# A change to a kernel

A Trainium2 kernel in Tile. Each change is traced through the code before it is run; then its result is given, and at the end why.

## The inputs

From the reference program:

~~~python
D_MODEL = 1024
BATCH = 1
SEQ = 256
DEPTH = 1
GRID_W = 64
CTX_LEN = 256
NA_HEADS = 8
NA_HEAD_DIM = 64
NA_WIDTH = NA_HEADS * NA_HEAD_DIM
NA_KH = 8
NA_KW = 16
DN_HEADS = 8
DN_DK = 64
DN_DV = 64
DN_QK_W = DN_HEADS * DN_DK
DN_WIDTH = DN_HEADS * DN_DV
DN_CONV_W = 2 * DN_QK_W + DN_WIDTH
DN_CHUNK = 64
CONV_K = 3
ROPE_BASE = 10000.0
EPS = 1e-6
PROJ_WIDTH = 4 * NA_WIDTH + DN_CONV_W + DN_WIDTH + 4 * DN_HEADS + 2 * D_MODEL
DEPTH_2 = 2
CHUNK = 64
SGU_GROUPS = 4
SGU_GROUP_DIM = 64
SGU_WIDTH = SGU_GROUPS * SGU_GROUP_DIM
SGU_BLOCK = 128
RET_HEADS = 4
RET_KDIM = 64
RET_VDIM = 64
POOL_WINDOWS = (2, 4, 8, 16)
POOL_GROUP_DIM = 64
POOL_WIDTH = 4 * POOL_GROUP_DIM
MLA_HEADS = 4
MLA_Q_RANK = 256
MLA_KV_RANK = 128
MLA_NOPE_DIM = 64
MLA_ROPE_DIM = 32
MLA_V_DIM = 64
Q_BLOCK = 128
N_BRANCH = 4
BRANCH_WIDTH = 256
D_FF = 2816
PLE_DIM = 256
ALPHA = (2 * DEPTH_2) ** 0.25
BETA = (8 * DEPTH_2) ** -0.25
LN_EPS = 1e-5
RMS_EPS = 1e-6
GN_EPS = 1e-5
IN_COLS = sum(IN_SIZES)
def setup_inputs(seed=0):
    out = dict(first_inputs(seed))
    for name, value in second_inputs(seed + 1).items():
        if name != "x":
            out[name + "_2"] = value
    return out
def setup_inputs(seed=0):
    import zlib
    import numpy as np
    out = dict(_drawn_inputs(seed))
    spreads = {}
    factors = {'ctx': 4.095,
     'mod_b': 8.0,
     'norm_w': 8.0,
     'na_q_norm': 8.0,
     'na_k_norm': 8.0,
     'na_rpb': 8.0,
     'dn_A_log': 2.939,
     'dn_norm_w': 8.0,
     'sgu_ln_g_2': 8.0,
     'sgu_ln_b_2': 8.0,
     'sgu_b_2': 3.332,
     'pool_scale_2': 5.162,
     'mla_q_norm_2': 8.0,
     'mla_kv_norm_2': 8.0}
    for name, (base, spread) in spreads.items():
        noise = np.random.default_rng([zlib.crc32(name.encode()), seed]).standard_normal(out[name].shape)
        drawn = base * np.exp(spread * noise) if base else spread * noise
        out[name] = jnp.asarray(drawn.astype(out[name].dtype))
    for name, factor in factors.items():
        out[name] = (out[name] * factor).astype(out[name].dtype)
    return out
~~~

## The kernel

This version passes the check below. Parts that the changes do not touch are left out, as marked.

~~~python
from contextlib import ExitStack
import concourse.bass as bass
import concourse.tile as tile
from concourse import mybir
FP32 = mybir.dt.float32
F32R = mybir.dt.float32r
I32 = mybir.dt.int32
ACT = mybir.ActivationFunctionType
ALU = mybir.AluOpType
AX = mybir.AxisListType
PSUM = bass.MemoryType.PSUM
D = 1024
T = 256
F = 2816
NF = F // 128
ALPHA = 4.0 ** 0.25
# ... lines 17 to 56 left out
COLS = {}
# ... lines 58 to 67 left out
NCOLS = _cols()
# ... lines 69 to 73 left out
class Kernel:
    def __init__(self, tc, ins, out, upto=None):
        self.tc, self.nc, self.i, self.out, self.upto = tc, tc.nc, ins, out, upto
        self.st = ExitStack()
        self.count, self.low = 0, "v"
        self.hold = []
    def pool(self, name, bufs=1, stack=None, **kw):
        return (stack or self.st).enter_context(self.tc.tile_pool(name=name, bufs=bufs, **kw))
    def load(self, key, part=0, parts=1, get=None):
        n = BW // parts
        raw = get()[:, 0:n] if get else self.raw_p.tile([128, n], FP32, tag="raw", name="raw")
        self.nc.sync.dma_start(out=raw, in_=self.i["W"][INDEX[key], :, part * n:(part + 1) * n])
        return raw
    def parts(self, raw, n, room=None):
# ... lines 88 to 90 left out
            h = self.h_p.tile([128, n], F32R, tag="wh", name="wh")
# ... lines 92 to 101 left out
    def block(self, key, part=0, parts=1, room=None):
        return self.parts(self.load(key, part, parts), BW // parts, room)
    def blockv(self, key, pat, **kw):
        h, lo = self.block(key)
        return h.rearrange(pat, **kw), lo.rearrange(pat, **kw)
    def halves(self, key, k, get=None):
        raw = get() if get else None
# ... lines 109 to 113 left out
    def mm3(self, out, a, b, first, last):
        mm = self.nc.tensor.matmul
        mm(out=out, lhsT=a[0], rhs=b[0], start=first, stop=False)
        mm(out=out, lhsT=a[0], rhs=b[1], start=False, stop=False)
        mm(out=out, lhsT=a[1], rhs=b[0], start=False, stop=last)
    def split(self, h, lo, src):
        self.nc.scalar.copy(out=h, in_=src)
        self.nc.vector.tensor_tensor(out=lo, in0=src, in1=h, op=ALU.subtract)
    def col(self, name, n=0):
        o, _ = COLS[name]
        return self.cols[:, o + n:o + n + 1]
    def cols_of(self, name):
        o, w = COLS[name]
        return self.cols[:, o:o + w]
    def bank(self, n=512):
        return self.st_p.tile([128, n], FP32, tag="st", name="ps")
    def pow_(self, out, x, mul, add):
        nc = self.nc
        nc.vector.tensor_scalar(out=out, in0=x, scalar1=mul, scalar2=add, op0=ALU.mult, op1=ALU.add)
        shape = list(out.shape)
        e = self.mhalf[0:shape[0], 0:1]
        if len(shape) == 3:
            e = e.unsqueeze(2)
        nc.gpsimd.tensor_tensor(out=out, in0=out, in1=e.to_broadcast(shape), op=ALU.pow)
    def run(self):
        nc = self.nc
# ... lines 140 to 156 stand in the diff
    def first(self, st):
        nc, I = self.nc, self.i
        acc_p, na_p = self.pool("acc1", 2, st, space=PSUM), self.pool("na1", 2, st, space=PSUM)
        self.raw_p, self.h_p, self.l_p = (self.pool(n, b, st) for n, b in (("raw1", 3), ("wh1", 4), ("wl1", 4)))
        one = self.pool("one1", 1, st)
        early_st = ExitStack()
        early = self.pool("early", 1, early_st, side="right")
        def tag(name, n, bufs, pool=one):
            def get(dt=FP32):
                return pool.tile([128, n], dt, tag=name, bufs=bufs, name=name)
# ... lines 167 to 173 stand in the diff
            return a
        def acc():
            return acc_p.tile([128, 512], FP32, tag="acc", name="acc")
        def nab(n=512):
            return na_p.tile([128, n], FP32, tag="na", name="nab")
        cT = one.tile([128, 8, 2], FP32, name="cT")
        nc.sync.dma_start(out=cT, in_=I["cT"])
        self.load_constants()
        rows = A16().rearrange("p (s d) -> p s d", s=4)
        sc = one.tile([128, 8, 2], FP32, name="sc")
        nc.scalar.activation(out=sc, in_=cT, func=ACT.Tanh, scale=0.5)
        nc.vector.scalar_tensor_tensor(out=sc, in0=sc, scalar=1.0, in1=cT, op0=ALU.add, op1=ALU.mult)
        nc.vector.tensor_scalar(out=sc, in0=sc, scalar1=0.5, scalar2=None, op0=ALU.mult)
        cs = one.tile([128, 8, 4], F32R, name="cs")
        nc.vector.tensor_copy(out=cs[:, :, 0:2], in_=sc)
# ... lines 189 to 196 stand in the diff
                    w = raw()
                    for k in range(2):
                        kk = 2 * kb + k
                        nc.tensor.matmul(out=ps[0:2, :], lhsT=sc[:, kk, :], rhs=w[:, k * 512:k * 512 + 512], start=(kk == 0), stop=(kk == 7))
# ... lines 201 to 207 left out
        def over_rms(n):
            ss = small(1, "ss")
            nc.scalar.activation(out=Q8()[:, 0:1024], in_=rows[:, n, :], func=ACT.Square, accum_out=ss)
# ... lines 211 to 213 left out
        modc = one.tile([128, 2, 8, 2], FP32, name="modc")
        def room():
            for get in (L4, QT4, L4, P4, L4, N4, L4, L4, KT8, NV8, X8, Q8):
# ... lines 217 to 226 left out
        for c in range(4):
# ... lines 228 to 231 left out
            for _ in mod_part(c, ps, lambda: next(blocks)):
                pass
            r = T2()[0:4, :]
            nc.scalar.copy(out=r, in_=ps[0:4, :])
            ps = self.bank()
            for q in range(4):
                nc.tensor.matmul(out=ps[:, 2 * q:2 * q + 2], lhsT=r[:, q * 128:(q + 1) * 128], rhs=sel4, start=True, stop=True)
            dst = modc[:, c // 2, (c % 2) * 4:(c % 2) * 4 + 4, :]
            nc.vector.tensor_tensor(out=dst, in0=ps[:, 0:8].rearrange("p (q s) -> p q s", s=2),
                                    in1=self.cols_of("mod_b")[:, c * 4:c * 4 + 4].unsqueeze(2).to_broadcast([128, 4, 2]), op=ALU.add)
        nc.sync.dma_start(out=rows[:, 2:4, :], in_=I["ctx"].rearrange("(t p) d -> p t d", p=128))
        nc.vector.scalar_tensor_tensor(out=modc[:, 1], in0=modc[:, 1], scalar=1.0,
                                       in1=self.cols_of("norm_w").unsqueeze(2).to_broadcast([128, 8, 2]), op0=ALU.add, op1=ALU.mult)
        o, w = C1["maskf"][0], C1["freq"][0] - C1["rope"][0]
        c1 = one.tile([128, 256 + w], FP32, name="c1")
        nc.sync.dma_start(out=c1[:, 0:256], in_=I["c1"][:, 128:384])
        nc.sync.dma_start(out=c1[:, 256:], in_=I["c1"][:, C1["rope"][0]:C1["freq"][0]])
        cc = {"trif": c1[:, 0:128], "trib": c1[:, 128:256]}
# ... lines 250 to 256 stand in the diff
        nc.sync.dma_start(out=mk[:, 0:256], in_=I["c1"][:, o:o + 256])
        for n in range(2):
# ... lines 259 to 271 stand in the diff
            xh, xl = xT[s]
            for g in range(2):
                for t in range(2):
                    ps = self.bank().rearrange("p (k t) -> p k t", k=4)
                    for k in range(4):
                        nc.tensor.transpose(ps[:, k, :], rows[:, 2 * s + t, (g * 4 + k) * 128:(g * 4 + k + 1) * 128], self.ident)
# ... lines 278 to 285 left out
                    sl = (slice(None), slice(g * 4, g * 4 + 4), slice(t * 128, t * 128 + 128))
                    nc.vector.tensor_copy(out=xh[sl], in_=v)
                    nc.vector.tensor_tensor(out=xl[sl], in0=v, in1=xh[sl], op=ALU.subtract)
        modulated(0, T2)
        def form_a(ps, key, ns=1):
# ... lines 291 to 293 left out
            for s in range(ns):
                for k, w in hv:
                    self.mm3(ps[:, s, :], w, (xT[s][0][:, k, :], xT[s][1][:, k, :]), k == 0, k == 7)
# ... lines 297 to 384 left out
        def l2rows(ps, mul, add, dst, rope_t):
# ... lines 386 to 392 left out
            s2 = rope[:, rope_t, 1].rearrange("p (g a b) -> p g a b", g=2, a=2)
# ... lines 394 to 414 left out
        ps = acc().rearrange("p (s t) -> p s t", s=2)
# ... lines 416 to 419 left out
        nc.scalar.copy(out=baT[0:32], in_=ps[0:32])
        ps = self.bank()
# ... lines 422 to 430 left out
        z, u, s1, s2, q1 = scratch(5)
# ... lines 432 to 453 left out
        ps = self.bank()
# ... lines 455 to 479 left out
        ps = self.bank()
# ... lines 481 to 698 left out
        st = [[step(d, n) for d in range(2)] for n in range(4)]
# ... lines 700 to 712 left out
        def od_part(d, t, get):
            po, tl = self.bank(), slice(t * 128, (t + 1) * 128)
# ... lines 715 to 728 left out
        for t in range(2):
# ... lines 730 to 734 left out
            nc.vector.tensor_tensor(out=hs(o), in0=hs(o), in1=ss.unsqueeze(2).to_broadcast([128, 8, 64]), op=ALU.mult)
# ... lines 736 to 738 left out
        weights2 = [self.pool(n, b, side="right") for n, b in (("raw2", 3), ("wh2", 4), ("wl2", 4))]
        yacc = X8().rearrange("p (m t) -> p m t", m=8)
        def gates(name, dst, m):
            ps = acc().rearrange("p (e t) -> p e t", e=2)
# ... lines 743 to 745 left out
        def branch(name, mb, u):
            ps = acc().rearrange("p (e t) -> p e t", e=2)
            hv = list(self.halves((name, mb), 4))
            for mm in range(2):
                sl = slice(mm * 128, (mm + 1) * 128)
                for k, w in hv:
                    self.mm3(ps[:, mm, :], (w[0][:, sl], w[1][:, sl]), (u[0][:, k, :], u[1][:, k, :]), k == 0, k == 3)
            return ps
        zd = QT4().rearrange("p (m t) -> p m t", m=4)
        def z_dn():
# ... lines 756 to 773 stand in the diff
        una = NV8(F32R).rearrange("p (a j t) -> p a j t", a=2, j=4)
        una = (una[:, 0], una[:, 1])
        zn = N4().rearrange("p (m t) -> p m t", m=4)
        for m in range(0, 4, 2):
            zm = zn[:, m:m + 2, :]
            z_tiles("z_na", m, zm)
            sl = slice(m, m + 2)
            nc.vector.tensor_tensor(out=zm, in0=zm, in1=oT[:, sl, :], op=ALU.mult)
            self.split(una[0][:, sl, :], una[1][:, sl, :], zm)
        self.low = "vp"
        g0 = mod_gate(0)
        for m in range(0, 8, 2):
            gates("g_na", yacc[:, m:m + 2, :], m)
            next(g0)
        next(g0)
        g1 = mod_gate(1)
        for mb in range(4):
            ps = branch("o_na", mb, una)
            sl = slice(2 * mb, 2 * mb + 2)
            nc.vector.scalar_tensor_tensor(out=yacc[:, sl, :], in0=yacc[:, sl, :], scalar=1.0, in1=ps, op0=ALU.add, op1=ALU.mult)
            next(g1)
        next(g1)
# ... lines 796 to 802 left out
        udn = Q8(F32R).rearrange("p (a j t) -> p a j t", a=2, j=4)
        udn = (udn[:, 0], udn[:, 1])
        self.split(udn[0], udn[1], odT)
        yb = B16(F32R).rearrange("p (a m t) -> p a m t", a=2, m=8)
        yh, yl = yb[:, 0], yb[:, 1]
        for mb in range(4):
            ps = branch("o_dn", mb, udn)
            sl = slice(2 * mb, 2 * mb + 2)
            a = T2().rearrange("p (e t) -> p e t", e=2)
            nc.vector.scalar_tensor_tensor(out=a, in0=gd[:, sl, :], scalar=1.0, in1=ps, op0=ALU.add, op1=ALU.mult)
# ... lines 813 to 836 stand in the diff
        self.rest = rest = self.pool("rest", 1, st)
        def tag(name, n, bufs):
            pool = two if name in ("XH", "XL", "T2", "U2", "YB") else rest
# ... lines 840 to 846 stand in the diff
        self.sgu = two.tile([128, 128], FP32, name="sgu")
# ... lines 848 to 863 stand in the diff
            acc = self.ffn(2, i, xt)
            if i == 0:
                plr = self.ple(1)
                next(plr)
            xt = self.norm(acc, 0.5, xa, i, 2, last=(i == 1))
            if i == 0:
                plr = next(plr)
    def acc1(self):
# ... lines 872 to 879 stand in the diff
        nc.sync.dma_start(out=pos, in_=self.i["pos"])
        fr = two.tile([128, 48], FP32, name="fr")
        o, w = C1["freq"]
        nc.sync.dma_start(out=fr, in_=self.i["c1"][:, o:o + w])
        pf = two.tile([128, 2], FP32, name="pf")
        nc.vector.tensor_copy(out=pf, in_=pos)
        self.rt = rt = two.tile([128, 304], FP32, name="rt")[:, 0:288].rearrange("p (c t f) -> p c t f", c=3, t=2)
        a, k, m = (self.T2()[:, 0:96].rearrange("p (t f) -> p t f", t=2) for _ in range(3))
        for t in range(2):
            nc.vector.tensor_scalar(out=a[:, t, :], in0=fr, scalar1=pf[:, t:t + 1], scalar2=None, op0=ALU.mult)
        rnd = 12582912.0
        nc.vector.tensor_scalar(out=k, in0=a, scalar1=0.15915494309189535, scalar2=None, op0=ALU.mult)
        nc.vector.tensor_scalar(out=k, in0=k, scalar1=rnd, scalar2=None, op0=ALU.add)
        nc.vector.tensor_scalar(out=k, in0=k, scalar1=-rnd, scalar2=None, op0=ALU.add)
        for c in (6.28125, 0.0019350051879882812, 3.0199159819e-07):
            nc.vector.scalar_tensor_tensor(out=a, in0=k, scalar=-c, in1=a, op0=ALU.mult, op1=ALU.add)
        nc.vector.tensor_scalar(out=a, in0=a, scalar1=3.1415925, scalar2=-3.1415925, op0=ALU.min, op1=ALU.max)
        nc.scalar.activation(out=rt[:, 1], in_=a, func=ACT.Sin)
        nc.vector.tensor_scalar(out=m, in0=a, scalar1=1.5707963, scalar2=-6.2831855, op0=ALU.is_gt, op1=ALU.mult)
        nc.vector.scalar_tensor_tensor(out=a, in0=a, scalar=1.5707964, in1=m, op0=ALU.add, op1=ALU.add)
        nc.vector.tensor_scalar(out=a, in0=a, scalar1=3.1415925, scalar2=-3.1415925, op0=ALU.min, op1=ALU.max)
        nc.scalar.activation(out=rt[:, 0], in_=a, func=ACT.Sin)
        nc.vector.tensor_scalar(out=rt[:, 2], in0=rt[:, 1], scalar1=-1.0, scalar2=None, op0=ALU.mult)
    def rope(self, dst, src, tmp, t, off, half):
        nc = self.nc
        n = src.shape[1]
        tab = lambda c: self.rt[:, c, t, off:off + half].unsqueeze(1)
        nc.vector.tensor_tensor(out=dst, in0=src, in1=tab(0).unsqueeze(1).to_broadcast([128, n, 2, half]), op=ALU.mult)
# ... lines 908 to 931 stand in the diff
            bn = self.small(12, "bn").rearrange("p (c s) -> p c s", c=2)
            for c in range(2):
                s = slice(c * 512, (c + 1) * 512)
                nc.vector.scalar_tensor_tensor(out=r[:, s], in0=acc[t, c], scalar=scale, in1=xa[:, t, s], op0=ALU.mult, op1=ALU.add)
# ... lines 936 to 940 left out
            if last:
                for c in range(2):
                    s = slice(c * 512, (c + 1) * 512)
# ... lines 944 to 947 left out
            for c in range(2):
                s = slice(c * 512, (c + 1) * 512)
                nc.vector.tensor_scalar(out=r[:, s], in0=r[:, s], scalar1=mv[:, 0:1], scalar2=rs, op0=ALU.subtract, op1=ALU.mult)
            for g in range(2):
                ps = self.bank().rearrange("p (k t) -> p k t", k=4)
                for k in range(4):
                    nc.tensor.transpose(ps[:, k, :], r[:, (g * 4 + k) * 128:(g * 4 + k + 1) * 128], self.ident)
                v = self.T2().rearrange("p (k t) -> p k t", k=4)
# ... lines 956 to 964 left out
        for t, r in enumerate(rs_):
            nc.gpsimd.tensor_tensor(out=xa[:, t, :], in0=r, in1=gb[:, 0, :], op=ALU.mult)
            nc.gpsimd.tensor_tensor(out=xa[:, t, :], in0=xa[:, t, :], in1=gb[:, 1, :], op=ALU.add)
            nc.gpsimd.tensor_scalar(out=xa[:, t, :], in0=xa[:, t, :], scalar1=ALPHA, scalar2=None, op0=ALU.mult)
        if j == 2 and not last:
            self.hold = [getattr(ins, "ins", ins), None]
        return xh, xl
    def up(self, ps, key, xt):
        w = self.blockv(key, "p (k c) -> p k c", k=8)
        for k in range(8):
            self.mm3(ps, (w[0][:, k, :], w[1][:, k, :]), (xt[0][:, k, :], xt[1][:, k, :]), k == 0, k == 7)
    def down(self, acc, w, a, first, last, ts=(0, 1), cs=(0, 1)):
        for t in ts:
            for c in cs:
                s, q = slice(c * 512, (c + 1) * 512), slice(t * 128, (t + 1) * 128)
                self.mm3(acc[t, c], (a[0][:, q], a[1][:, q]), (w[0][:, s], w[1][:, s]), first, last)
    def spare(self):
        for _ in range(2):
# ... lines 983 to 986 left out
    def down_tail(self, acc, kept, n, first):
        kept = kept[n:] + kept[:n]
        for cs in ((0,), (1,)):
            for m, (w, a) in enumerate(kept):
# ... lines 991 to 997 stand in the diff
        def down(f):
            if f < NF - TAIL:
                self.down(acc, self.block(("down", j, i, f)), todo[f], f == 0, False)
                return
            w = self.block(("down", j, i, f), room=next(spare, None))
            self.down(acc, w, todo[f], False, f == NF - 1, (0,))
            kept.append((w, todo[f]))
        for f in range(NF):
            ps = self.bank().rearrange("p (a t) -> p a t", a=2)
            for a in range(2):
                self.up(ps[:, a, :], ("up", j, i, f, a), xt)
                if f == 0 and a == 1:
                    self.low = "v"
            s = self.T2().rearrange("p (a t) -> p a t", a=2)
            nc.scalar.activation(out=s[:, 0, :], in_=ps[:, 0, :], func=ACT.Silu)
            nc.vector.tensor_tensor(out=s[:, 1, :], in0=s[:, 0, :], in1=ps[:, 1, :], op=ALU.mult)
            if f < NF - 6:
                g = self.H2(F32R)
            else:
                if f % 2 == 0:
                    more.append(self.YB(F32R))
                g = more[-1][:, f % 2 * 512:f % 2 * 512 + 512]
            g = g.rearrange("p (a t) -> p a t", a=2)
            self.split(g[:, 0, :], g[:, 1, :], s[:, 1, :])
# ... lines 1022 to 1027 stand in the diff
        return acc
    def ple(self, i):
        nc = self.nc
        p = self.U2().rearrange("p (k t) -> p k t", k=2)
        nc.sync.dma_start(out=p, in_=self.i["pT"][i])
        ph = self.M6(F32R)[:, 0:1024].rearrange("p (a k t) -> p a k t", a=2, k=2)
        self.split(ph[:, 0], ph[:, 1], p)
        acc = self.rows_acc()
        for k in range(2):
            self.down(acc, self.block(("ple", i, k)), (ph[:, 0, k, :], ph[:, 1, k, :]), k == 0, k == 1)
        yield
        out = self.PL8().rearrange("p (t d) -> p t d", t=2)
        for t in range(2):
# ... lines 1041 to 1046 stand in the diff
        for k0 in (0, 4):
            w = [self.block(("pg", i, k)) for k in range(k0, k0 + 4)]
            for t in range(2):
                for k in range(k0, k0 + 4):
                    self.down(acc, w[k - k0], (xt[0][:, k, :], xt[1][:, k, :]), k == 0, k == 7, (t,))
        for t in range(2):
            for c in range(2):
                s = slice(c * 512, (c + 1) * 512)
                th = self.T2()
                nc.scalar.activation(out=th, in_=acc[t, c], func=ACT.Tanh, scale=0.5)
                nc.vector.scalar_tensor_tensor(out=th, in0=th, scalar=1.0, in1=plr[:, t, s], op0=ALU.add, op1=ALU.mult)
                nc.vector.scalar_tensor_tensor(out=xa[:, t, s], in0=th, scalar=0.5, in1=xa[:, t, s], op0=ALU.mult, op1=ALU.add)
    def to_T(self, src, n, t, dst, width=128):
        nc = self.nc
        ps = self.bank().rearrange("p (j t) -> p j t", j=4)
        for j in range(n):
            nc.tensor.transpose(ps[0:width, j, :], src[:, j * width:(j + 1) * width], self.ident)
        nc.scalar.copy(out=dst[0:width, :, t * 128:(t + 1) * 128], in_=ps[0:width, 0:n, :])
    def token_mix(self, i, xt, xa):
        nc, I = self.nc, self.i
        def rows(g, width=512, batch=1):
            ps = [self.acc1() for _ in range(2)]
            for k0 in range(0, 4, batch):
                ws = [self.blockv(("win", i, g, k0 + n), "p (k n) -> p k n", k=2) for n in range(batch)]
# ... lines 1071 to 1084 left out
        def put(n, src):
            y = self.YB(F32R).rearrange("p (a k t) -> p a k t", a=2, k=2)
            self.split(y[:, 0], y[:, 1], src)
            ys[n] = (y[:, 0], y[:, 1])
        def latent(ps):
# ... lines 1090 to 1156 left out
            pT = [self.M4().rearrange("p (h q) -> p h q", h=4), self.H2().rearrange("p (h q) -> p h q", h=4)]
            parts = []
            for t, hh in ((0, (0, 1, 2, 3)), (1, (0, 1)), (1, (2, 3))):
# ... lines 1160 to 1168 left out
                p = self.T2().rearrange("p (h k) -> p h k", h=n)
# ... lines 1170 to 1172 left out
                nc.vector.tensor_tensor(out=p, in0=p, in1=sm.unsqueeze(2).to_broadcast([128, n, nk]), op=ALU.mult)
                parts.append((t, hh[0], n, p))
            yield
            for t, h0, n, p in parts:
                pp = self.bank().rearrange("p (c h q) -> p c h q", h=n, q=128)
                for c in range(t + 1):
                    for a in range(n):
                        nc.tensor.transpose(pp[:, c, a, :], p[:, a, c * 128:(c + 1) * 128], self.ident)
                nc.scalar.copy(out=pT[0][:, h0:h0 + n, t * 128:(t + 1) * 128], in_=pp[:, 0])
                if t:
                    nc.scalar.copy(out=pT[1][:, h0:h0 + n, :], in_=pp[:, 1])
            yield
            po = self.bank().rearrange("p (j t) -> p j t", j=2)
            for h in range(4):
                o = po[64 * (h % 2):64 * (h % 2) + 64, h // 2, :]
                sl = slice(h * 64, h * 64 + 64)
                nc.tensor.matmul(out=o, lhsT=mv[:, 0, sl], rhs=pT[0][:, h, :], start=True, stop=False)
                nc.tensor.matmul(out=o[:, 128:256], lhsT=mv[:, 1, sl], rhs=pT[1][:, h, :], start=False, stop=True)
            put(3, po)
# ... lines 1192 to 1198 stand in the diff
                self.rope(v4(part(a, t, 512)), v4(ps[t]), v4(part(a, 2 + t, 512)), t, 0, 32)
            sT = self.M6().rearrange("p (h i) -> p h i", h=4)
            o, w = C2["ret"]
            nc.sync.dma_start(out=sT, in_=I["c2"][:, o:o + w].rearrange("p (h i) -> p h i", h=4))
            ps = yield
            rv, sg = (self.H2().rearrange("p (t c) -> p t c", t=2) for _ in range(2))
            for t in range(2):
                self.to_T(part(a, t, 512), 4, t, qkT)
            for t in range(2):
                nc.scalar.copy(out=rv[:, t, :], in_=ps[t][:, 0:256])
# ... lines 1209 to 1211 left out
            for h in range(4):
                sl, j = slice(64 * (h % 2), 64 * (h % 2) + 64), h // 2
                s = self.bank()
                nc.tensor.matmul(out=s[:, 0:256], lhsT=qkT[sl, 2 + j, 0:128], rhs=qkT[sl, j, :], start=True, stop=True)
# ... lines 1216 to 1222 stand in the diff
                for h in range(4):
                    sl = slice(h * 64, h * 64 + 64)
                    if t == 0:
# ... lines 1226 to 1231 left out
                bc = lambda a: a.unsqueeze(2).to_broadcast([128, 4, 64])
# ... lines 1233 to 1243 left out
            for t, d in enumerate(ds):
                for j in range(2):
                    nc.tensor.transpose(yT[:, j, t * 128:(t + 1) * 128], d[:, 2 * j:2 * j + 2, :].rearrange("p h c -> p (h c)"), self.ident)
            put(1, yT)
            yield
        def gating_pooling(ps):
            vl, pz = (self.H2().rearrange("p (t c) -> p t c", t=2) for _ in range(2))
            r1, r2 = self.R4(), self.R4()
            lg = r1[:, 0:512].rearrange("p (a c) -> p a c", a=2)
            for a in range(2):
                nc.sync.dma_start(out=lg[:, a, :], in_=I["sgu_gb"][i, a].partition_broadcast(128))
            sw = r2[:, 0:512].rearrange("p (g t) -> p g t", g=4)
            nc.sync.dma_start(out=sw, in_=I["sgu_w"][i])
            nc.gpsimd.tensor_tensor(out=sw, in0=sw, in1=self.sgu.unsqueeze(1).to_broadcast([128, 4, 128]), op=ALU.mult)
            sb = r2[0:1, 512:1024]
            nc.sync.dma_start(out=sb, in_=I["sgu_b"][i])
# ... lines 1260 to 1262 left out
            nc.sync.dma_start(out=mat, in_=I["c2"][:, o:o + w].rearrange("p (g t) -> p g t", g=4))
            wp = gb[:, 1536:1664].rearrange("p (j d) -> p j d", j=2)
            nc.sync.dma_start(out=wp, in_=I["pool_w"][i])
            for t in range(2):
                nc.scalar.copy(out=pz[:, t, :], in_=ps[t][:, 256:512])
# ... lines 1268 to 1270 left out
                nc.vector.bn_stats(out=bn, in_=v)
                nc.vector.bn_aggr(out=mv2, in_=bn)
                self.pow_(rs, mv2[:, 1:2], 1.0, 4e-5)
                nc.vector.tensor_scalar(out=v, in0=v, scalar1=mv2[:, 0:1], scalar2=rs, op0=ALU.subtract, op1=ALU.mult)
                nc.gpsimd.tensor_tensor(out=v, in0=v, in1=lg[:, 0, :], op=ALU.mult)
                nc.gpsimd.tensor_tensor(out=v, in0=v, in1=lg[:, 1, :], op=ALU.add)
            yield
            e = self.XH()
            part = lambda n: e[:, n * 512:(n + 1) * 512].rearrange("p (j t) -> p j t", j=2)
            pp = self.bank().rearrange("p (j t) -> p j t", j=2)
            for g in range(4):
                o = pp[64 * (g % 2):64 * (g % 2) + 64, g // 2, :]
                sl = slice(g * 64, g * 64 + 64)
                nc.tensor.matmul(out=o, lhsT=pz[:, 0, sl], rhs=mat[:, g, 0:256], start=True, stop=False)
                nc.tensor.matmul(out=o[:, 128:256], lhsT=pz[:, 1, sl], rhs=mat[:, g, 256:384], start=False, stop=True)
            pl = part(0)
            nc.scalar.copy(out=pl, in_=pp)
            uT = self.H2().rearrange("p (j t) -> p j t", j=2)
            pu = self.acc1().rearrange("p (j t) -> p j t", j=2)
            for j in range(2):
                self.up(pu[:, j, :], ("sgu_u", i, j), xt)
            double_gelu(uT, pu, part(1))
            yield
            pp = [self.bank(512) for _ in range(2)]
            y = part(2)
            for g in range(4):
                sl, j = slice(64 * (g % 2), 64 * (g % 2) + 64), g // 2
                o = pp[j][sl, 0:256]
                nc.tensor.matmul(out=o, lhsT=wp[sl, j, :], rhs=pl[sl, j, :], start=True, stop=True)
            for j in range(2):
                nc.scalar.activation(out=y[:, j, :], in_=pp[j][:, 0:256], func=ACT.Identity, scale=self.cols_of(("ps", i))[:, j:j + 1])
            put(2, y)
# ... lines 1303 to 1315 left out
        def branch(n):
# ... lines 1317 to 1328 left out
            for c in range(2):
                w = self.blockv(("br", i, n, c), "p (k n) -> p k n", k=2)
                for m2 in range(2):
                    m = 4 * c + 2 * m2
                    ps = self.acc1().rearrange("p (a t) -> p a t", a=2)
                    for a in range(2):
                        sl = slice((2 * m2 + a) * 128, (2 * m2 + a + 1) * 128)
                        for k in range(2):
                            self.mm3(ps[:, a, :], (w[0][:, k, sl], w[1][:, k, sl]), (ys[n][0][:, k, :], ys[n][1][:, k, :]), k == 0, k == 1)
# ... lines 1338 to 1342 left out
        def go(*gens):
            for g in gens:
                next(g)
# ... lines 1346 to 1353 left out
        pool = gating_pooling(rows(3))
        go(pool, lat, ret, pool, br[0], lat, ret, br[0], pool, lat, ret, br[0], pool, br[0])
        for n in range(4):
# ... lines 1357 to 1363 stand in the diff
        kept, spare = [], self.spare()
        for k in range(8):
            a, w = (mt[0][:, k, :], mt[1][:, k, :]), self.block(("wo", i, k), room=next(spare, None))
            self.down(acc, w, a, k == 0, k == 7, (0,))
            kept.append((w, a))
        self.down_tail(acc, kept, 5, True)
        return acc
def _consts():
# ... lines 1372 to 1375 left out
    def put(c, table, name, a):
        o, w = table[name]
        c[:, o:o + w] = np.asarray(a).reshape(128, w)
    put(c1, C1, "ident", np.eye(128))
    put(c1, C1, "trif", p[:, None] <= p[None, :])
    put(c1, C1, "trib", p[:, None] >= p[None, :])
    put(c1, C1, "maskf", np.where(p[None, :] >= p[:, None], 0.0, -BIG))
    put(c1, C1, "maskb", np.where(p[None, :] <= p[:, None], 0.0, -BIG))
# ... lines 1384 to 1417 left out
def layout(inp):
# ... lines 1419 to 1421 left out
    w_in = inp["w_in"][0]
# ... lines 1423 to 1427 left out
    def put(key, a):
        a = a.reshape(128, -1)
        W[INDEX[key], :, :a.shape[1]] = a
    def kpc(a, k):
        return a.reshape(k, 128, -1).transpose(1, 0, 2)
    for c in range(6):
        for k in range(4):
            put(("mod", c, k), kpc(inp["mod_w"][0][k * 256:(k + 1) * 256, c * 512:(c + 1) * 512], 2))
    for name in ("dn", "z_dn", "z_na", "g_na", "g_dn"):
        for m in range(sizes[name] // 128):
            put((name, m), kpc(w_in[:, off[name] + m * 128:off[name] + (m + 1) * 128], 8))
    put(("ba",), kpc(w_in[:, off["b"]:off["b"] + 32], 8))
    for name in ("na_k", "na_v", "na_q"):
        for k in range(4):
            put((name, k), kpc(w_in[k * 256:(k + 1) * 256, off[name]:off[name] + 512], 2))
# ... lines 1443 to 1450 stand in the diff
    def pc(name, a):
        o, w = COLS[name]
        cols[:, o:o + w] = np.asarray(a).reshape(128, w)
    pc("norm_w", col(inp["norm_w"][0], 8))
    pc("mod_b", col(inp["mod_b"][0], 24))
    pc("conv", inp["conv_w"][0].reshape(3, 12, 128).transpose(2, 1, 0))
    pc("qn", np.tile(inp["na_q_norm"][0], 2))
    pc("kn", np.tile(inp["na_k_norm"][0], 2))
    pc("dnn", np.tile(inp["dn_norm_w"][0], 2))
    for i in range(2):
        for j in (1, 2, 3):
            pc((f"g{j}", i), col(inp[f"ln{j}_g_2"][i], 8))
            pc((f"b{j}", i), col(inp[f"ln{j}_b_2"][i], 8))
        pc(("ps", i), col(inp["pool_scale_2"][i], 2))
        pc(("mq", i), col(inp["mla_q_norm_2"][i], 2))
        pc(("mkv", i), col(inp["mla_kv_norm_2"][i], 1))
        for j in (1, 2):
            wu, wd = inp[f"ffn{j}_up_2"][i], inp[f"ffn{j}_down_2"][i]
            for f in range(NF):
                for a in range(2):
                    o = a * F + f * 128
                    put(("up", j, i, f, a), kpc(wu[:, o:o + 128], 8))
                put(("down", j, i, f), wd[f * 128:(f + 1) * 128])
        w2 = inp["w_in_2"][i]
        at = lambda lo, hi: w2[:, lo:hi]
        groups = (at(1792, 2208), at(512, 1024), at(1024, 1536), np.concatenate([at(256, 512), at(1536, 1792)], 1))
        for g, w in enumerate(groups):
            w = np.pad(w, ((0, 0), (0, 512 - w.shape[1])))
            for k in range(4):
                put(("win", i, g, k), kpc(w[k * 256:(k + 1) * 256], 2))
        for m in range(2):
            put(("sgu_u", i, m), kpc(at(m * 128, (m + 1) * 128), 8))
        put(("uq", i), kpc(inp["mla_w_uq_2"][i], 2))
        put(("ukv", i), inp["mla_w_ukv_2"][i])
        for n in range(4):
            for m in range(8):
                o = 2208 + n * 1024 + m * 128
                put(("gate", i, n, m), kpc(at(o, o + 128), 8))
            for c in range(2):
                put(("br", i, n, c), kpc(inp["w_branch_2"][i, n][:, c * 512:(c + 1) * 512], 2))
        for k in range(8):
            put(("wo", i, k), inp["w_out_2"][i][k * 128:(k + 1) * 128])
            put(("pg", i, k), inp["w_ple_gate_2"][i][k * 128:(k + 1) * 128])
        for k in range(2):
            put(("ple", i, k), inp["w_ple_2"][i][k * 128:(k + 1) * 128])
    ck = np.arange(64)
    dx = np.clip(ck[None, :] - ck[:, None], -15, 15) + 15
    out = {
        "W": W,
        "cols": cols,
        "x": inp["x"][0],
        "ctx": inp["ctx"][0],
        "cT": np.stack([col(inp["c"][0], 8), col(inp["c_ctx"], 8)], -1),
# ... lines 1504 to 1510 stand in the diff
    out["pT"] = inp["p_2"][:, 0].reshape(2, 256, 2, 128).transpose(0, 3, 2, 1)
    out["sgu_gb"] = np.stack([inp["sgu_ln_g_2"], inp["sgu_ln_b_2"]], 1)
    out["sgu_w"] = inp["sgu_w_2"].transpose(0, 3, 1, 2)
    out["sgu_b"] = inp["sgu_b_2"].reshape(2, 1, 512)
    out["pool_w"] = inp["pool_w_2"].reshape(2, 2, 2, 64, 64).transpose(0, 2, 3, 1, 4).reshape(2, 128, 2, 64)
    out["c1"], out["c2"] = _consts()
    return {k: np.ascontiguousarray(v) for k, v in out.items()}
def kernel(**inputs):
# ... lines 1519 to 1524 left out
    out = nc.dram_tensor("out", (T, D), FP32, kind="ExternalOutput").ap()
# ... lines 1526 to 1528 left out
    return r.results[0]["out"].reshape(1, T, D)
~~~

## The check

Each version is built for the chip and then run in the instruction-level simulator with its race detector on. The run must end, and the outputs must be finite and agree with the reference within bounds. A version can fail by a data race, a semaphore race, a deadlock, NaN or inf, wrong values, a read of memory that it has not written, or a refusal by the build. The simulator fills memory that was never written with NaN and refuses most reads of bytes that still belong to an earlier tile. Tile gives a tile its slot at its first write; tiles of one tag take their slots in the order in which the code first writes them, while other ready work may be reordered; a deadlock over slots is found when the kernel is built. The race detector takes semaphore waits and drains, with what follows from them, as order. Queue order serves between TensorE's matmuls and transposes, except in the row-tile case below; on another engine it does not order a compute instruction's write after an earlier compute instruction's read, whatever the distance. It also counts as data races, when nothing orders them, two engines on one PSUM bank and 32-partition quadrant, reads included; two matmuls from different row tiles of one tiling mode into one bank and quadrant; and two Pool instructions in which different Q7 cores both read or both write the same 16 partitions, the cores being counted from each operand's start partition. A wait on an engine's compute instruction covers its earlier compute instructions. Most reads of SBUF or PSUM bytes last written under another tensor's name are refused, padding included.

## Change 1, to the kernel above

~~~diff
--- before.py
+++ after.py
@@ -140,17 +140,20 @@
         with self.st:
             one = self.one = self.pool("one")
             self.st_p = self.pool("st", 4, space=PSUM)
-            self.cols = one.tile([128, 192], FP32, name="cols")[:, 0:NCOLS]
+            self.cols = one.tile([128, 208], FP32, name="cols")[:, 0:NCOLS]
             self.ident = one.tile([128, 128], FP32, name="ident")
-            self.mhalf = self.pool("edge", side="right").tile([128, 24], FP32, name="mhalf")[:, 0:1]
+            self.identR = one.tile([128, 128], F32R, name="identR")
+            def tag(name):
+                return lambda dt=FP32: one.tile([128, 2048], dt, tag=name, bufs=1, name=name)
+            self.XHa, self.XLa, self.X8 = (tag(n) for n in ("XHa", "XLa", "X8"))
+            self.xt0 = self.new_xt(0)
+            self.mhalf = one.tile([128, 16], FP32, name="mhalf")[:, 0:1]
+            self.ones = self.pool("edge", side="right").tile([128, 24], FP32, name="ones")[:, 0:1]
             nc.vector.memset(self.mhalf, -0.5)
             with ExitStack() as s1:
-                x1 = self.first(s1)
-                if self.upto == "first":
-                    nc.sync.dma_start(out=self.out.rearrange("(t p) d -> p t d", p=128), in_=x1)
-                    return
+                xt = self.first(s1)
             with ExitStack() as s2:
-                self.second(s2, x1)
+                self.second(s2, xt)
     def load_constants(self):
         self.nc.scalar.dma_start(out=self.ident, in_=self.i["c1"][:, 0:128])
         self.nc.scalar.dma_start(out=self.cols, in_=self.i["cols"])
@@ -167,7 +170,7 @@
             return get
         A16, B16, Q8, NV8, L4 = tag("A16", 4096, 1, early), tag("B16", 4096, 1), tag("Q8", 2048, 2), tag("NV8", 2048, 1), tag("L4", 1024, 5)
         Y2, QT4, KT8, N4, QR2 = tag("Y2", 512, 4), tag("QT4", 1024, 1), tag("KT8", 2048, 1, early), tag("N4", 1024, 1), tag("QR2", 512, 2, early)
-        P4, PR, MR, S1, X8 = tag("P4", 1024, 1, early), tag("PR", 256, 2, early), tag("MR", 512, 1), tag("S1", 512, 2, early), tag("X8", 2048, 1, self.one)
+        P4, PR, MR, S1, X8 = tag("P4", 1024, 1, early), tag("PR", 256, 2, early), tag("MR", 512, 1), tag("S1", 512, 2, early), self.X8
         T2, U2, F2 = tag("T2", 512, 3), tag("U2", 512, 2), tag("F2", 512, 2)
         def small(n, name, shape=None):
             a = one.tile([128, n], FP32, tag="sm" + name, bufs=2, name=name)
@@ -189,8 +192,6 @@
         nc.vector.tensor_tensor(out=cs[:, :, 2:4], in0=sc, in1=cs[:, :, 0:2], op=ALU.subtract)
         sel4 = one.tile([4, 2], FP32, name="sel4")
         nc.vector.tensor_tensor(out=sel4, in0=self.ident[0:4, 0:2], in1=self.ident[0:4, 2:4], op=ALU.add)
-        sel3 = one.tile([4, 1], FP32, name="sel3")
-        nc.vector.tensor_tensor(out=sel3, in0=sel4[:, 0:1], in1=self.ident[0:4, 1:2], op=ALU.add)
         def mod_part(c, ps, raw=None):
             for kb in range(4):
                 if c == 3 and kb % 2:
@@ -250,7 +251,7 @@
         for n in ("rope", "namask"):
             a = 256 + C1[n][0] - C1["rope"][0]
             cc[n] = c1[:, a:a + C1[n][1]]
-        identR = one.tile([128, 128], F32R, name="identR")
+        identR = self.identR
         nc.vector.tensor_copy(out=identR, in_=self.ident)
         maskR = []
         mk = T2()
@@ -259,13 +260,13 @@
             m = one.tile([128, 128], F32R, name=f"mask{n}")
             nc.vector.tensor_copy(out=m, in_=mk[:, n * 128:n * 128 + 128])
             maskR.append(m)
-        ones = one.tile([128, 16], FP32, name="ones")[:, 0:1]
+        ones = self.ones
         nc.vector.memset(ones, 1.0)
-        ab = one.tile([128, 32], FP32, name="ab")
+        ab = one.tile([128, 48], FP32, name="ab")[:, 0:32]
         nc.sync.dma_start(out=ab[:, 0:16], in_=I["dt_bias"].partition_broadcast(128))
         nc.sync.dma_start(out=ab[:, 16:32], in_=I["a_log"].partition_broadcast(128))
         xT = {}
-        xT[0] = tuple(one.tile([128, 8, 256], F32R, name=n) for n in ("xh", "xl"))
+        xT[0] = self.xt0
         xc = B16(F32R).rearrange("p (a k t) -> p a k t", a=2, k=8)
         xT[1] = (xc[:, 0], xc[:, 1])
         def modulated(s, get):
@@ -756,18 +757,18 @@
             for m in range(0, 4, 2):
                 z_tiles("z_dn", m, zd[:, m:m + 2, :])
         self.low = "p"
-        gate = None
+        gcol = one.tile([128, 8], FP32, name="gcol")
         def mod_gate(c):
-            nonlocal gate
             ps = nab()
             yield from mod_part(4 + c, ps)
             r = MR()[0:4, :]
             nc.scalar.copy(out=r, in_=ps[0:4, :])
-            nc.sync.dma_start(out=r[1:2, :], in_=I["mod_bg"][:, c * 512:(c + 1) * 512])
             ps = nab()
-            nc.tensor.matmul(out=ps, lhsT=sel3.to_broadcast([4, 128]), rhs=r, start=True, stop=True)
-            gate = gate if c else N4()
-            nc.scalar.mul(out=gate[:, c * 512:(c + 1) * 512], in_=ps, mul=0.5)
+            for q in range(4):
+                nc.tensor.matmul(out=ps[:, 2 * q:2 * q + 2], lhsT=r[:, q * 128:(q + 1) * 128], rhs=sel4, start=True, stop=True)
+            g = gcol[:, c * 4:c * 4 + 4]
+            nc.vector.tensor_tensor(out=g, in0=ps[:, 0:8].rearrange("p (q s) -> p q s", s=2)[:, :, 0], in1=self.cols_of("mod_b")[:, 16 + c * 4:20 + c * 4], op=ALU.add)
+            nc.vector.tensor_scalar(out=g, in0=g, scalar1=0.5, scalar2=None, op0=ALU.mult)
             yield
         self.low = "p"
         z_dn()
@@ -813,24 +814,19 @@
             nc.vector.tensor_tensor(out=a, in0=a, in1=yacc[:, sl, :], op=ALU.add)
             self.split(yh[:, sl, :], yl[:, sl, :], a)
         self.raw_p, self.h_p, self.l_p = weights2
-        ps = [[acc() for _ in range(2)], [nab() for _ in range(2)]]
-        for c in range(2):
+        x0 = Q8().rearrange("p (k t) -> p k t", k=8)
+        nc.sync.dma_start(out=x0, in_=I["xT"])
+        xt = self.new_xt(0)
+        for m in range(8):
+            w = self.blockv(("out", m), "p (k c) -> p k c", k=8)
+            ps = (acc if m % 2 else nab)()[:, 0:256]
             for k in range(8):
-                w = self.block(("out", k), c, 2)
-                for t in range(2):
-                    tl = slice(t * 128, (t + 1) * 128)
-                    self.mm3(ps[t][c], (yh[:, k, tl], yl[:, k, tl]), w, k == 0, k == 7)
-        x1 = X8().rearrange("p (t d) -> p t d", t=2)
-        xs = [L4() for _ in range(2)]
-        for t in range(2):
-            nc.sync.dma_start(out=xs[t], in_=I["x"][t * 128:(t + 1) * 128, :])
-        for c in range(2):
-            s = slice(c * 512, (c + 1) * 512)
-            for t in range(2):
-                nc.vector.tensor_tensor(out=x1[:, t, s], in0=ps[t][c], in1=gate[:, s], op=ALU.mult)
-                nc.vector.tensor_tensor(out=x1[:, t, s], in0=x1[:, t, s], in1=xs[t][:, s], op=ALU.add)
-        return x1
-    def second(self, st, x1):
+                self.mm3(ps, (w[0][:, k, :], w[1][:, k, :]), (yh[:, k, :], yl[:, k, :]), k == 0, k == 7)
+            v = T2()[:, 0:256]
+            nc.vector.scalar_tensor_tensor(out=v, in0=ps, scalar=gcol[:, m:m + 1], in1=x0[:, m, :], op0=ALU.mult, op1=ALU.add)
+            self.split(xt[0][:, m, :], xt[1][:, m, :], v)
+        return xt
+    def second(self, st, xt):
         nc, I = self.nc, self.i
         self.acc_p = self.pool("acc2", 4, st, space=PSUM)
         self.two = two = self.pool("two", 1, st)
@@ -840,7 +836,7 @@
             def get(dt=FP32):
                 return pool.tile([128, n], dt, tag=name, bufs=bufs, name=name)
             return get
-        self.XH, self.XL, self.R4 = tag("XH", 2048, 2), tag("XL", 2048, 2), tag("R4", 1024, 2)
+        self.XH, self.XL, self.R4 = tag("XH", 2048, 1), tag("XL", 2048, 1), tag("R4", 1024, 2)
         self.H2, self.T2, self.U2 = tag("H2", 512, 7), tag("T2", 512, 4), tag("U2", 512, 2)
         self.GB, self.P8, self.PL8, self.G8 = tag("GB", 2048, 1), tag("P8", 2048, 1), tag("PL8", 2048, 1), tag("G8", 2048, 2)
         self.YB, self.M4, self.M6 = tag("YB", 1024, 3), tag("M4", 1024, 4), tag("M6", 1536, 1)
@@ -848,16 +844,22 @@
         nc.sync.dma_start(out=self.sgu, in_=I["c2"][:, 0:128])
         self.half = two.tile([1, 64], FP32, name="half")
         nc.vector.memset(self.half, 0.5)
-        self.rope_tables()
-        xt = self.transposed(x1)
+        xa = self.X8().rearrange("p (t d) -> p t d", t=2)
+        plr = None
+        def first_rows():
+            for t in range(2):
+                for c in range(2):
+                    ps = self.bank()
+                    for k in range(4):
+                        for a in range(2):
+                            nc.tensor.matmul(out=ps[:, k * 128:(k + 1) * 128], lhsT=xt[a][:, 4 * c + k, t * 128:(t + 1) * 128], rhs=self.identR, start=a == 0, stop=a == 1)
+                    nc.scalar.mul(out=xa[:, t, c * 512:(c + 1) * 512], in_=ps, mul=ALPHA)
+        def first_ple():
+            nonlocal plr
+            plr = self.ple_rows(0)
         self.low = "p"
-        plr = self.ple(0)
-        next(plr)
-        plr = next(plr)
-        xa = x1
-        nc.gpsimd.tensor_scalar(out=xa, in0=xa, scalar1=ALPHA, scalar2=None, op0=ALU.mult)
         for i in range(2):
-            xt = self.norm(self.ffn(1, i, xt), 0.5, xa, i, 0)
+            xt = self.norm(self.ffn(1, i, xt, {4: first_rows, 7: self.rope_tables, 10: first_ple} if i == 0 else {}), 0.5, xa, i, 0)
             acc = self.token_mix(i, xt, xa)
             xt = self.norm(acc, 0.5, xa, i, 1)
             self.ple_gate(i, xt, xa, plr)
@@ -872,8 +874,8 @@
         return self.acc_p.tile([128, 512], FP32, tag="acc", name="acc")
     def small(self, n, name):
         return self.two.tile([128, n], FP32, tag="sm" + name, bufs=3, name=name)
-    def new_xt(self):
-        return tuple(a(F32R).rearrange("p (k t) -> p k t", k=8) for a in (self.XH, self.XL))
+    def new_xt(self, n):
+        return tuple(a(F32R).rearrange("p (k t) -> p k t", k=8) for a in ((self.XH, self.XL) if n else (self.XHa, self.XLa)))
     def rope_tables(self):
         nc, two = self.nc, self.two
         pos = two.tile([128, 2], I32, name="pos")
@@ -908,24 +910,13 @@
         for a in range(2):
             nc.vector.tensor_tensor(out=tmp[:, :, a, :], in0=src[:, :, 1 - a, :], in1=tab(2 - a).to_broadcast([128, n, half]), op=ALU.mult)
         nc.vector.tensor_tensor(out=dst, in0=dst, in1=tmp, op=ALU.add)
-    def transposed(self, x):
-        nc = self.nc
-        xh, xl = self.new_xt()
-        for g in range(2):
-            for t in range(2):
-                ps = self.bank().rearrange("p (k t) -> p k t", k=4)
-                for k in range(4):
-                    nc.tensor.transpose(ps[:, k, :], x[:, t, (g * 4 + k) * 128:(g * 4 + k + 1) * 128], self.ident)
-                sl = (slice(None), slice(g * 4, g * 4 + 4), slice(t * 128, t * 128 + 128))
-                self.split(xh[sl], xl[sl], ps)
-        return xh, xl
     def norm(self, acc, scale, xa, i, j, last=False):
         nc = self.nc
         gb = self.GB().rearrange("p (a d) -> p a d", a=2)
         for a in range(2):
             nc.sync.dma_start(out=gb[:, a, :], in_=self.i["lngb"][i, j, a].partition_broadcast(128))
         gcol, bcol = self.cols_of((f"g{j + 1}", i)), self.cols_of((f"b{j + 1}", i))
-        xh, xl = (None, None) if last else self.new_xt()
+        xh, xl = (None, None) if last else self.new_xt(0 if j == 2 else 1)
         rs_ = []
         for t in range(2):
             r = self.R4()
@@ -991,7 +982,7 @@
                 self.down(acc, w, a, first and m == 0, m == len(kept) - 1, (1,), cs)
     def rows_acc(self):
         return {(t, c): self.acc1() for t in range(2) for c in range(2)}
-    def ffn(self, j, i, xt):
+    def ffn(self, j, i, xt, between={}):
         nc = self.nc
         acc = self.rows_acc()
         todo, kept, spare, more = [], [], self.spare(), []
@@ -1022,6 +1013,8 @@
             todo.append((g[:, 0, :], g[:, 1, :]))
             if f >= 2:
                 down(f - 2)
+            if f in between:
+                between[f]()
         down(NF - 2)
         down(NF - 1)
         self.down_tail(acc, kept, 5, False)
@@ -1041,6 +1034,21 @@
             for c in range(2):
                 nc.scalar.copy(out=out[:, t, c * 512:(c + 1) * 512], in_=acc[t, c])
         yield out
+    def ple_rows(self, i):
+        nc = self.nc
+        p = self.U2().rearrange("p (k t) -> p k t", k=2)
+        nc.sync.dma_start(out=p, in_=self.i["pT"][i])
+        ph = self.M6(F32R)[:, 0:1024].rearrange("p (a k t) -> p a k t", a=2, k=2)
+        self.split(ph[:, 0], ph[:, 1], p)
+        w = [self.block(("ple", i, k)) for k in range(2)]
+        out = self.PL8().rearrange("p (t d) -> p t d", t=2)
+        for t in range(2):
+            acc = {(t, c): self.bank() for c in range(2)}
+            for k in range(2):
+                self.down(acc, w[k], (ph[:, 0, k, :], ph[:, 1, k, :]), k == 0, k == 1, (t,))
+            for c in range(2):
+                nc.scalar.copy(out=out[:, t, c * 512:(c + 1) * 512], in_=acc[t, c])
+        return out
     def ple_gate(self, i, xt, xa, plr):
         nc = self.nc
         acc = self.rows_acc()
@@ -1192,7 +1200,7 @@
             yield
         def retention(ps):
             qkT = self.M4().rearrange("p (j t) -> p j t", j=4)
-            a = self.XH()
+            a = self.XHa()
             part = lambda x, n, w: x[:, n * w:(n + 1) * w]
             for t in range(2):
                 v4 = lambda a: a.rearrange("p (n h d) -> p n h d", n=8, h=2)
@@ -1216,7 +1224,7 @@
                 nc.tensor.matmul(out=s[:, 256:384], lhsT=qkT[sl, 2 + j, 128:256], rhs=qkT[sl, j, 128:256], start=True, stop=True)
                 nc.vector.tensor_tensor(out=sT[:, h, :], in0=s[:, 0:384], in1=sT[:, h, :], op=ALU.mult)
             yield
-            b = self.XL()
+            b = self.XLa()
             ds = []
             for t in range(2):
                 y = self.bank(256).rearrange("p (h c) -> p h c", h=4)
@@ -1357,7 +1365,7 @@
             for _ in range(1 if n == 0 else 5):
                 go(br[n])
         mer = mers[0]
-        mt = self.new_xt()
+        mt = self.new_xt(0)
         for m in range(0, 8, 2):
             self.split(mt[0][:, m:m + 2, :], mt[1][:, m:m + 2, :], mer[:, m:m + 2, :])
         acc = self.rows_acc()
@@ -1443,8 +1451,8 @@
     for name in ("na", "dn"):
         for m in range(4):
             put(("o_" + name, m), kpc(inp["w_o_" + name][0][:, m * 256:(m + 1) * 256], 4))
-    for k in range(8):
-        put(("out", k), inp["w_out"][0][k * 128:(k + 1) * 128])
+    for m in range(8):
+        put(("out", m), kpc(inp["w_out"][0][:, m * 128:(m + 1) * 128], 8))
     def col(a, n):
         return np.asarray(a).reshape(n, 128).T
     cols = np.zeros((128, NCOLS), f)
@@ -1504,7 +1512,7 @@
         "dt_bias": inp["dn_dt_bias"][0].reshape(16),
         "a_log": inp["dn_A_log"][0].reshape(16),
         "rpb": inp["na_rpb"][0][:, 4:11][:, :, dx].transpose(2, 0, 1, 3),
-        "mod_bg": inp["mod_b"][:, 2048:],
+        "xT": inp["x"][0].T.reshape(8, 128, 256).transpose(1, 0, 2),
     }
     out["lngb"] = np.stack([np.stack([inp[f"ln{j}_g_2"], inp[f"ln{j}_b_2"]], 1) for j in (1, 2, 3)], 1)
     out["pos"] = inp["positions_2"].reshape(2, 128).T
~~~

### Trace

1. Hunks in order.
- run: `cols` becomes 208 wide. `identR`, tags `XHa`, `XLa`, `X8` (bufs=1) and `mhalf` are in pool `one`; `ones` takes the `edge` pool; `upto` goes.
- first: `X8` is the shared getter; `sel3` is removed; `identR`, `ones` and `xT[0]` become the shared tiles; `ab` is padded.
- `mod_gate`: a column form `gcol` replaces the row gate, with no `mod_bg` DMA.
- Output projection: transposed, banks from `acc`/`nab`, `x0` in Q8, result in `new_xt(0)`.
- second: `XH`, `XL` drop from bufs 2 to 1; `xa` comes from `X8`; `first_rows`, `rope_tables` and `first_ple` run inside the first FFN.
- `new_xt(n)`: n=0 gives XHa/XLa, n=1 gives XH/XL. `transposed` is removed; `norm` picks by j.
- `ffn(between)`, and new `ple_rows`.
- retention: `a`, `b` move to XHa, XLa. The merge uses `new_xt(0)`.
- layout: `("out", m)` holds column blocks; `xT` replaces `mod_bg`.

2. Pool `one`. XHa and XLa are 8 KiB each and replace one1's `xh`, `xl` in the first part. In the second part they offset the 16 KiB lost by XH and XL. The remaining growth is some hundred bytes (`identR` 512 for the second part, `cols` 64, `mhalf` 64, `ab` 64). The first part's total needs the unseen widths of `rope` and `namask`, so no sum is formed.

3. `mod_gate`. `r` is [4, 512]; for q=0..3, lhsT `r[:, q*128:(q+1)*128]` is [4,128] and rhs `sel4` is [4,2], so `ps[:, 2q:2q+2]` is written. Column 0 of `sel4` is e0+e2, which sums the high and low rows of c. The `[:, :, 0]` view takes columns 0,2,4,6. The bias columns are 16..19 for c=0 and 20..23 for c=1, within the 24 of `mod_b`. Each matmul has start=True and none accumulates, so clearing the bank's bits loses nothing: the Trainium skill's PSUM page says that only bits are cleared. VectorE has one PSUM input. The 0.5 factor is kept. Closed.

4. Output projection. `kpc(w_out[:, m*128:(m+1)*128], 8)` gives [128, 8, 128], which is 1024 columns and fits a block. lhsT is `w[0][:, k, :]` and rhs is `yh[:, k, :]` of [128,256], so `ps` is output column by token. `xT` is `x.T` reshaped to (8,128,256) and transposed to [p,k,t], so `x0[:, m, :]` matches. For m=0, 3 and 7 the scalar is `gcol[:, m:m+1]`, per partition. The values agree with the removed form.

5. Does `xt = self.new_xt(0)` meet the old `xT[0]` in the one slot of XHa? The printed uses of `xT` are in `modulated` and `form_a`, which both precede the projection in code order. None is printed after `new_xt(0)`, so the slot can be released before the first `self.split(xt[0]...)`. Closed as far as the printed lines show.

6. `first_rows` at f=4. For t, c: four k, each with a=0 (start) and a=1 (stop), writing `ps[:, k*128:...]`. The k=1 start clears the bank's bits, but k=0's sum is already complete and its data stays. Operands are F32R on both sides. `identR` was written in `first`. `xt` in the closure is still the initial one, because the assignment from `norm` follows the return of `ffn`. Four `scalar.mul` calls cover `xa`; `norm` reads it later. Closed.

7. `rope_tables` at f=7 takes three of four T2 slots; the f=7 `s` has had its last reader by then. `ple_rows` at f=10 holds two weight blocks of four, and two banks of four per t. Its inputs are DMA'd and split before use, and `plr` is set before `ple_gate`. Closed.

8. Rotation of xt. Initial xt: XHa. `norm` with j=0 uses `new_xt(0 if j == 2 else 1)`, so XH/XL. In `token_mix`, xt therefore occupies the only XH slot and the only XL slot. Retention's `a` and `b` go to XHa and XLa, whose previous tile (the FFN's xt) is finished. The merge's `mt` reuses XHa after `a`. So far consistent.

9. Does anything else in `token_mix` take XH? Yes: `gating_pooling`, in its second step, has `e = self.XH()`, and no hunk touches that line. With the former bufs=2, xt held one slot and `a`, then `e`, used the other. Now there is one slot, held by `xt[0]`.

10. When is `e` first written? `pl = part(0)` then `nc.scalar.copy(out=pl, in_=pp)`, in the fourth entry of `go(pool, lat, ret, pool, br[0], ...)`. The slot is released only after every reader of `xt[0]`. Later readers in code order: `self.up(pu[:, j, :], ("sgu_u", i, j), xt)` a few lines below, and the `("gate", i, n, m)` products for the branches. The gate lines (1317 to 1328) are left out, but the gate weights are cut from `w_in_2` with the same `kpc(…, 8)` contraction as the `sgu_u` projection of xt.

11. Could those readers be moved before the copy, so that the slot frees? The sgu_u matmuls need only weights, an `acc` bank and xt, so they might be hoisted. The gates of later branches are different. `double_gelu(uT, pu, part(1))` passes `e` storage to the step that consumes `pu`. The third pool step writes `pp[j]` from `rhs=pl[...]`, so those st tiles cannot be first written before the copy. Tiles of one tag are first written in code order, so every later `bank()` waits behind them. Branch 2's `acc1()` products need `ys[2]`, made from `y = part(2)`, so the later `acc1()` tiles wait behind that too. Branch 3's gate products come after both and need a bank from one of these tags.

12. The cycle: copy into `e` → XH slot → release of `xt[0]` → later gate matmuls → a PSUM slot behind tiles that depend on `pl` or `ys[2]` → the copy into `e`. No schedule breaks it unless all gates avoid both PSUM tags, and the first and second parts' pools give no third PSUM tag to the second part (st 4 + acc2 4 fill the 8 banks). The finding stands.

13. Remaining places. `norm` with j=1 takes XH again, after token_mix's readers. j=2 takes XHa after `mt`. i=1 repeats the same pattern and the same cycle. `spare` (lines 983 to 986) is left out and is not guessed at.

14. Ranking. Arithmetic, layouts and new PSUM groups check out. The one fault is `e = self.XH()` against a tag cut to one buffer while xt lives in it. It holds on every schedule and would be met when the kernel is built, as a deadlock over slots, before anything runs. The small doubt lies in the unseen gate lines. The forecast is a deadlock.

Verdict before the run: it deadlocks (chance of passing: 6 in 100).

### Result

The version deadlocked.

~~~text
DeadlockException: Deadlock detected!
Tile GB_9733 (needed by I-9734, InstDMACopy from kernel.py::917) is waiting for a slot of tag 'GB' (without tag= or offset=, a tile's tag is its name) of pool 'rest' (bufs=1); all of that tag's slots are held by GB_8017.
Tile XH_8110 (needed by I-8120, InstTensorCopy from kernel.py::1295) is waiting for a slot of tag 'XH' (without tag= or offset=, a tile's tag is its name) of pool 'two' (bufs=1); all of that tag's slots are held by XH_7456.
Tile M6_14159 (needed by I-14160, InstDMACopy from kernel.py::1210) is waiting for a slot of tag 'M6' (without tag= or offset=, a tile's tag is its name) of pool 'rest' (bufs=1); all of that tag's slots are held by M6_11856.
Tile wh_8681 (needed by I-8683, InstTensorCopy from kernel.py::94) is waiting for a slot of tag 'wh' (without tag= or offset=, a tile's tag is its name) of pool 'wh2' (bufs=4); all of that tag's slots are held by wh_8549, wh_8583, wh_8619, wh_8649.
Tile raw_8771 (needed by I-8772, InstDMACopy from kernel.py::85) is waiting for a slot of tag 'raw' (without tag= or offset=, a tile's tag is its name) of pool 'raw2' (bufs=3); all of that tag's slots are held by raw_8679, raw_8709, raw_8741.
If the tiles on a line above must be live at the same time, raise bufs= for their tag or give some of them another tag.
  line 1534, in kernel: with tile.TileContext(nc, schedule_with_timeline_sim=True) as tc:
~~~

## Trying a fix

Steps 9 to 12 found it: XH_8110, written at line 1295, waits for XH_7456 in pool 'two' (bufs=1). GB_9733, waiting for GB_8017, follows behind. The pooling scratch must leave tag XH; XHa serves, as retention's `a` precedes it there as before.

~~~diff
--- before.py
+++ after.py
@@ -1284,5 +1284,5 @@
                 nc.gpsimd.tensor_tensor(out=v, in0=v, in1=lg[:, 1, :], op=ALU.add)
             yield
-            e = self.XH()
+            e = self.XHa()
             part = lambda n: e[:, n * 512:(n + 1) * 512].rearrange("p (j t) -> p j t", j=2)
             pp = self.bank().rearrange("p (j t) -> p j t", j=2)
~~~

The scratch no longer needs the slot of the live xt. XHa now carries the FFN's xt, `a`, `e` and `mt` in turn, each with printed last uses before the next must proceed; `a` then `e` shared one slot before the change too. No space is added. Remaining risks are a left-out use of XH or XL during token mixing, or a value fault that the deadlock hid. Chance of passing: 87 in 100.

The patched version passed the check.

The pass confirms that moving `e` off `XH` removes the deadlock, with the rest of the change kept; the patched version was not run on a chip. It cures the fault and gives up no part of the change: `e` waits for `a`, as before. The forecast's "each with printed last uses" is not true: lines 1226 to 1231, 1233 to 1243 and 1303 to 1315, where `a` and `e` may still be read, are left out.

## Why change 1 failed

The deciding rule comes from Tile's behaviour and the message: a tag with bufs=1 cannot give a second tile while the first still has readers to come, and the build deadlocks where those readers are themselves stuck behind the second tile.

Before the change bufs=2 protected the line: xt held one slot, and `a`, then `e`, used the other.

On a chip. The build stops while the instructions are being ordered, so no program exists and nothing reaches a chip.

The trace in hindsight. Steps 9 and 10 decided it. Step 12's closing path, "a PSUM slot behind tiles that depend on `pl` or `ys[2]`", is not what the message lists: no `st` or `acc` tile appears there, and the waits shown besides XH are on `wh`, `raw`, `GB` and `M6`. Steps 10 to 12 leaned on the left-out gate lines; the result settles that the cycle exists, not that path. Step 8's "So far consistent" for `XHa` agrees with the patched version, which puts `e` there as well.

To carry over. When a change lowers `bufs` of a tag, search every remaining request for that tag, and check that no tile whose slot the request needs has a reader that must itself wait for the requested tile's work, directly or through the slots of other tags.
